# A change to a kernel

A Trainium2 kernel in raw Bass. Each change is traced through the code before it is run; then its result is given, and at the end why.

## The inputs

From the reference program:

~~~python
D_MODEL = 1024
BATCH = 1
SEQ = 512
DEPTH = 1
HEAD_DIM = 64
N_HEADS = D_MODEL // HEAD_DIM
SB_HEADS = N_HEADS // 4
SWA_HEADS = N_HEADS // 2
SWA_KV_HEADS = SWA_HEADS // 4
MOBA_HEADS = N_HEADS - SB_HEADS - SWA_HEADS
SB_W = SB_HEADS * HEAD_DIM
SWA_W = SWA_HEADS * HEAD_DIM
SWA_KV_W = SWA_KV_HEADS * HEAD_DIM
MOBA_W = MOBA_HEADS * HEAD_DIM
MIX_W = SB_W + SWA_W + MOBA_W
IN_W = 3 * SB_W + SWA_W + 2 * SWA_KV_W + 3 * MOBA_W
Q_BLOCK = 128
WINDOW = 128
MOBA_BLOCK = 256
MOBA_TOPK = 3
NUM_BUCKETS = 32
MAX_DISTANCE = 128
BIAS_HEADS = SWA_HEADS + MOBA_HEADS
N_EXPERTS = 32
TOP_K = 4
D_FF = D_MODEL
SWIGLU_LIMIT = 7.0
SWIGLU_ALPHA = 1.702
MOE_BLOCK = 256
EPS = 1e-6
NEG = -1e30
kernel_name = "hymba_style_sb_swa_moba_moe_trunk"
_drawn_inputs = setup_inputs
def setup_inputs(seed: int = 0) -> dict:
    key = jax.random.key(seed)
    ks = jax.random.split(key, 20)
    f32 = jnp.float32
    nrm = lambda k, shape, s: jax.random.normal(k, shape, f32) * s
    return {
        "x": nrm(ks[0], (BATCH, SEQ, D_MODEL), 1.0),
        "c": nrm(ks[1], (BATCH, D_MODEL), 1.0),
        "w_in": nrm(ks[2], (DEPTH, D_MODEL, IN_W), D_MODEL ** -0.5),
        "w_out": nrm(ks[3], (DEPTH, MIX_W, D_MODEL), MIX_W ** -0.5),
        "g_norm_mix": 1.0 + nrm(ks[4], (DEPTH, D_MODEL), 0.1),
        "g_norm_ffn": 1.0 + nrm(ks[5], (DEPTH, D_MODEL), 0.1),
        "g_group": 1.0 + nrm(ks[6], (DEPTH, MIX_W), 0.1),
        "w_mod": nrm(ks[7], (DEPTH, D_MODEL, 6 * D_MODEL), 0.5 * D_MODEL ** -0.5),
        "b_mod": nrm(ks[8], (DEPTH, 6 * D_MODEL), 0.02),
        "swa_sinks": nrm(ks[9], (DEPTH, SWA_HEADS), 1.0),
        "rel_bias": nrm(ks[10], (NUM_BUCKETS, BIAS_HEADS), 0.5),
        "w_router": nrm(ks[11], (DEPTH, D_MODEL, N_EXPERTS), D_MODEL ** -0.5),
        "b_router": nrm(ks[12], (DEPTH, N_EXPERTS), 0.01),
        "w_gate_up": nrm(ks[13], (DEPTH, N_EXPERTS, D_MODEL, 2 * D_FF), D_MODEL ** -0.5),
        "b_gate_up": nrm(ks[14], (DEPTH, N_EXPERTS, 2 * D_FF), 0.02),
        "w_down": nrm(ks[15], (DEPTH, N_EXPERTS, D_FF, D_MODEL), D_FF ** -0.5),
        "b_down": nrm(ks[16], (DEPTH, N_EXPERTS, D_MODEL), 0.02),
        "g_final": 1.0 + nrm(ks[17], (D_MODEL,), 0.1),
    }
def setup_inputs(seed=0):
    import zlib
    import numpy as np
    out = dict(_drawn_inputs(seed))
    spreads = {}
    factors = {'swa_sinks': 4.415, 'b_router': 5.638, 'b_gate_up': 8.0, 'b_down': 8.0}
    for name, (base, spread) in spreads.items():
        noise = np.random.default_rng([zlib.crc32(name.encode()), seed]).standard_normal(out[name].shape)
        drawn = base * np.exp(spread * noise) if base else spread * noise
        out[name] = __import__('jax').numpy.asarray(drawn.astype(out[name].dtype))
    for name, factor in factors.items():
        out[name] = (out[name] * factor).astype(out[name].dtype)
    return out
~~~

## The kernel

This version passes the check below. Parts that the changes do not touch are left out, as marked.

~~~python
from contextlib import ExitStack
import numpy as np
import concourse.bass as bass
from concourse import mybir
F32 = mybir.dt.float32
F32R = mybir.dt.float32r
I32 = mybir.dt.int32
U32 = mybir.dt.uint32
ALU = mybir.AluOpType
ACT = mybir.ActivationFunctionType
AX = mybir.AxisListType.X
P = 128
D = 1024
T = 512
NT = T // P
C = D // P
HD = 64
E = 32
TOPK = 4
BUCKETS = 32
EPS = 1e-6
NEG = -1e30
LIMIT = 7.0
ALPHA = 1.702
MAX_TILES = T * TOPK // P + E - 1
BAND = 384
SB_Q, SB_K, SB_V, SW_Q, SW_K, SW_V, MB_Q, MB_K, MB_V, IN_W = 0, 256, 512, 768, 1280, 1408, 1536, 1792, 2048, 2304
Q_COLS = [SB_Q, SB_Q + P, SB_K, SB_K + P, *range(SW_Q, SW_K, P), SW_K, MB_Q, MB_Q + P, MB_K, MB_K + P]
UNITS = [("sb", 0), ("sw", 0), ("mb", 0), ("sw", 1), ("sb", 1), ("sw", 2), ("mb", 1), ("sw", 3),
         ("sb", 2), ("sw", 4), ("mb", 2), ("sw", 5), ("sb", 3), ("sw", 6), ("mb", 3), ("sw", 7)]
SOFT_UNITS = sum(kind != "sb" for kind, _ in UNITS)
ROWS = [("gt1", 2), ("sc2", 4), ("sh2", 3), ("gt2", 5)]
RING = 6
CHUNKS = 12
# ... lines 35 to 47 left out
def build(nc, x, c, w_in, w_out, g_mix, g_ffn, g_group, w_mod, b_mod, sinks, table, w_router, b_router,
          w_gate_up, b_gate_up, w_down, b_down, g_final, onehot, masks, out):
    band_dram = nc.dram_tensor("band_dram", (12, P, BAND), F32, kind="Internal").ap()
    h2_dram = nc.dram_tensor("h2_dram", (T, D), F32, kind="Internal").ap()
    ys = nc.dram_tensor("ys", (T * TOPK, D), F32, kind="Internal").ap()
    ctx = ExitStack()
    with ctx:
        BASE = 16896
        def at(name, kb, shape, dt=F32):
            return nc.alloc_sbuf_tensor_at(name, shape, dt, offset=BASE + int(kb * 1024))
        def sem(name):
            return ctx.enter_context(nc.semaphore(name))
        PS = ctx.enter_context(nc.psum_tensor("PS", [P, 8, 512], F32))
        PSF = PS[:].rearrange("p b n -> p (b n)")
        X = at("X", 0, [P, NT, D])
        RINGB = at("RINGB", 16, [P, RING, 2048])
        WIN = at("WIN", 16, [P, C, IN_W])
        WOUT = at("WOUT", 32, [P, C, D])
        MERG = at("MERG", 64, [P, NT, D])
        UB1 = [at("UA1", 176, [P, 2048]), at("UB1", 184, [P, 2048])]
        UB2 = [at("UA2", 80, [P, 2048]), at("UB2", 16, [P, 2048])]
        BROW = at("BROW", 24, [1, 2, 512])
        ROW = {"sc2": at("SC2", 88, [P, D]), "sh2": at("SH2", 92, [P, D]),
               "gt1": at("GT1", 196, [P, D]), "gt2": at("GT2", 200, [P, D])}
        MB = at("MB", 96, [P, 2, C, 512])
        QKT = at("QKT", 128, [P, 13, T])
        KSW = at("KSW", 28, [P, T])
        V = at("V", 154, [P, NT, 640])
        HT = at("HT", 164, [P, C, T])
        XN = at("XN", 180, [P, NT, D])
        BT = at("BT", 164, [P, 12, 256])
        CSB = at("CSB", 192, [P, C, P])
        MT = at("MT", 128, [P, C, T])
        MTF = MT[:].rearrange("p c t -> p (c t)").rearrange("p (t d) -> p t d", t=NT)
        XN2 = at("XN2", 64, [P, NT, D])
        H2T = at("H2T", 96, [P, C, T])
        BW = at("BW", 164, [64, 3 * D])
        BHT = at("BHT", 176, [64, 3 * D], F32R)
        BR = at("BR", 144, [64, 3 * D], F32R)
        WH = at("WH", 64, [P, 3, 2048], F32R)
        WL = at("WL", 88, [P, 3, 2048], F32R)
        XG = at("XG", 176, [P, D])
        XH = at("XH", 156, [P, C, P], F32R)
        XL = at("XL", 160, [P, C, P], F32R)
        AH = at("AH", 164, [P, 2, 4, P], F32R)
        AL = at("AL", 168, [P, 2, 4, P], F32R)
        Y = at("Y", 172, [P, D])
        GC = at("GC", 180, [P, 512])
        UC = at("UC", 182, [P, 512])
        SG = at("SG", 184, [P, 512])
        AC = at("AC", 186, [P, 2, 512])
        TOKF = at("TOKF", 190, [P, 2, 48])
        TOKC = at("TOKC", 190.5, [P, 2], I32)
        ROWC = at("ROWC", 190.53125, [P, 2], I32)
        SEL = at("SEL", 192, [64, P], F32R)
        TOKV = at("TOKV", 192.5, [P, NT * TOPK])
        ROWV = at("ROWV", 192.5625, [P, NT * TOPK])
        TILEV = at("TILEV", 192.625, [P, 48])
        IOTA = at("IOTA", 193, [P, P])
        ID2 = at("ID2", 193.5, [64, E])
        WJ = at("WJ", 193.75, [P, NT, 8])
        TILE_E = at("TILE_E", 194.0625, [1, 48], I32)
        LAST = at("LAST", 194.25, [1, 8], I32)
        WR = at("WR", 194.5, [P, C, E])
        BRT = at("BRT", 195.5, [P, E])
        ID = at("ID", 204, [P, P])
        NTRI = at("NTRI", 204.5, [P, P])
        NONE_ = at("NONE", 205, [P, P])
        ONES = at("ONES", 205.5, [P, P])
        SLT = at("SLT", 206, [P, P])
        SMALL = at("SMALL", 206.5, [P, 216])
        BANDH = at("BANDH", 88, [BUCKETS, BAND])
        BANDM = at("BANDM", 89.5, [12, BAND])
        BANDS = at("BANDS", 91, [12, BAND])
        GFFN = at("GFFN", 96, [P, D])
        TMP = [at("TMP0", 100, [P, D]), at("TMP1", 104, [P, D])]
        RT = at("RT", 156, [P, 32, P])
        def rt(a, b=0, t=NT):
            return RT[:, a, 0:b or P].rearrange("p (t e) -> p t e", t=t)
        L, M8, IF, LM, EXPJ = rt(0), rt(1, 32), rt(3, 32), rt(4, 32), rt(5, 32)
        I8 = RT[:, 2, 0:32].bitcast(U32).rearrange("p (t e) -> p t e", t=NT)
        OH = RT[:, 6:10, :].rearrange("p b (j e) -> p b j e", e=E)
        MK2, MK3, SLOT, MASK = rt(10), rt(11), rt(12), rt(16)
        SUM4 = RT[:, 13, 0:NT]
        CNT, TL, TSTART = RT[:, 13, 32:64], RT[:, 13, 64:96], RT[:, 13, 96:128]
        TEND = [RT[:, 14, 0:32], RT[:, 14, 32:64]]
        SJ = RT[:, 14, 64:80].rearrange("p (t j) -> p t j", t=NT)
        TE = RT[0:1, 14, 80:128]
        IOTAE = RT[:, 15, 0:E]
        IOTA48 = RT[0:1, 15, 64:112]
        TT = RT[0:1, 17:29, :].rearrange("p b n -> p (b n)").rearrange("p (i e) -> p i e", e=E)
        GR = at("GR", 16, [P, NT, TOPK, D])
        PAST = at("PAST", 112, [P, NT * TOPK, 48])
        INT = at("INT", 115, [P, NT * TOPK, 48])
        WHO = at("WHO", 118, [P, NT * TOPK, 2, 48])
        SLOTS = at("SLOTS", 124, [P, NT * TOPK, P])
        TA = at("TA", 132, [P, NT * TOPK])
        MA = at("MA", 132.0625, [P, NT * TOPK])
        EMPTY = at("EMPTY", 132.125, [P, 48])
        AC2 = at("AC2", 96, [P, NT, D])
        GF = at("GF", 112, [P, D])
        FJ = at("FJ", 116, [P, NT, D])
        _o = [0]
        def small(n):
            _o[0] += n
            return SMALL[:, _o[0] - n:_o[0]]
        cT, cS, gmixc, ggrc, bsc, bsh = (small(C) for _ in range(6))
        G1, SH1 = small(C), small(C)
        ss, rs = small(4), small(4)
        gss, grs = small(12), small(12)
        sinkb = small(8)
        farb = small(4)
        mx = [small(4), small(4)]
        negm = [small(4), small(4)]
        den = [small(4), small(4)]
        esink = [small(4), small(4)]
        rden = [small(4), small(4)]
        sg = small(C)
        BANDT = small(12)[0:BUCKETS]
        consts = sem("consts")
        x_in, c_in, win_in, band_in = sem("x_in"), sem("c_in"), sem("win_in"), sem("band_in")
        swap_in = sem("swap_in")
        wout_in, wr_in, bias_in, misc_in = sem("wout_in"), sem("wr_in"), sem("bias_in"), sem("misc_in")
        mod_in = [sem("mod_in0"), sem("mod_in1")]
        act_step, dve_step, pool_step = sem("act_step"), sem("dve_step"), sem("pool_step")
        mod_used, rows_kept = sem("mod_used"), sem("rows_kept")
        dve_mean, slots_ready, g_ffn_in, iotas, sum_ready = (sem("dve_mean"), sem("slots_ready"), sem("g_ffn_in"),
                                                          sem("iotas"), sem("sum_ready"))
        c_silu, c_wide = sem("c_silu"), sem("c_wide")
        squares, roots, xn_ready = sem("squares"), sem("roots"), sem("xn_ready")
        turned, kept = sem("turned"), sem("kept")
        proj_done, q_kept, v_kept = sem("proj_done"), sem("q_kept"), sem("v_kept")
        band_done, band_kept, band_out = sem("band_done"), sem("band_kept"), sem("band_out")
        scores_done, set_free, pv_done = sem("scores_done"), sem("set_free"), sem("pv_done")
        logs_ready, drop_ready, drop_masked = sem("logs_ready"), sem("drop_ready"), sem("drop_masked")
# ... lines 183 to 202 left out
        x_v = x[0].rearrange("(t p) d -> p t d", p=P)
        out_v = out[0].rearrange("(t p) d -> p t d", p=P)
        wmod_v = w_mod[0].rearrange("(p k) (v h n) -> v h p k n", p=P, v=6, h=2)
        bmod_v = b_mod[0].rearrange("(v h a n) -> v h a n", v=6, h=2, a=1)
        gu_v = w_gate_up.rearrange("l e (p k) (g h n) -> (l e) h p (k g) n", p=P, g=2, h=2)
        down_v = w_down.rearrange("l e (h p q r) n -> (l e) h q p (r n)", h=2, p=P, q=2)
        def col8(v):
            return v.rearrange("(p k) -> p k", k=C)
        def rep(v, n):
            return v.rearrange("(a n) -> a n", a=1).broadcast_to([P, n])
        def nth(u, *kinds):
            return sum(k in kinds for k, _ in UNITS[:u + 1])
        def sb_blocks():
            return [(qt, kt) for qt in range(NT) for kt in range(qt + 1)]
        def sw_blocks():
            return [(qt, kt) for qt in range(NT) for kt in ((qt - 1, qt) if qt else (0,))]
        @block.sync
        def _(sp):
            sp.dma_start(cT, col8(c[0])).then_inc(c_in, 16)
            sp.dma_start(gmixc, col8(g_mix[0])).then_inc(c_in, 16)
            sp.dma_start(bsh, col8(b_mod[0, 0:D])).then_inc(c_in, 16)
            sp.dma_start(bsc, col8(b_mod[0, D:2 * D])).then_inc(c_in, 16)
            sp.dma_start(X[:], x_v).then_inc(x_in, 16)
            def mod_chunk(n, v, h, row):
                b = n % 2
                if n >= 2:
                    sp.wait_ge(mod_used, n - 1)
                sp.dma_start(MB[:, b], wmod_v[v, h]).then_inc(mod_in[b], 16)
                if row:
                    sp.dma_start(BROW[0:1, b, :], bmod_v[v, h]).then_inc(mod_in[b], 16)
            n = 0
            for v in (1, 0):
                for h in range(2):
                    mod_chunk(n, v, h, False)
                    n += 1
            sp.dma_start(WIN[:], w_in[0].rearrange("(p k) n -> p k n", p=P)).then_inc(win_in, 16)
            sp.dma_start(ggrc, col8(g_group[0])).then_inc(misc_in, 16)
            sp.dma_start(sinkb, sinks[0:1, :].broadcast_to([P, 8])).then_inc(misc_in, 16)
            sp.dma_start(farb, table[31:32, 8:12].broadcast_to([P, 4])).then_inc(misc_in, 16)
            sp.wait_ge(proj_done, 21)
            sp.wait_ge(q_kept, 9)
            for p0 in (0, 64):
                sp.dma_start(KSW[p0:p0 + 64, :], QKT[64 - p0:128 - p0, 8, :]).then_inc(swap_in, 16)
            for _, v in ROWS:
                for h in range(2):
                    mod_chunk(n, v, h, True)
                    n += 1
            sp.wait_ge(band_out, 16)
            sp.dma_start(BT[:], bass.AP(band_dram.tensor, P - 1, [[BAND - 1, P], [P * BAND, 12], [1, 256]])).then_inc(band_in, 16)
            sp.dma_start(WOUT[:], w_out[0].rearrange("(p k) n -> p k n", p=P)).then_inc(wout_in, 16)
            sp.wait_ge(mod_used, 12)
            sp.dma_start(GFFN[:], rep(g_ffn[0], D)).then_inc(g_ffn_in, 16)
            sp.dma_start(WR[:], w_router[0].rearrange("(p k) e -> p k e", p=P)).then_inc(wr_in, 16)
            sp.dma_start(BRT[:], b_router[0:1, :].broadcast_to([P, E])).then_inc(wr_in, 16)
            sp.wait_ge(set_free, len(UNITS))
            for k in range(2):
                sp.dma_start(BW[32 * k:32 * k + 32, 0:2 * D], b_gate_up[0]).then_inc(bias_in, 16)
# ... lines 260 to 310 left out
        @block.tensor
        def _(pe):
            pe.wait_ge(consts, 1)
            def turn(src, j, bank):
                for t in range(NT):
                    last = pe.transpose(PS[:, bank, t * P:(t + 1) * P], src[:, t, j:D:C], ID[:])
                last.then_inc(turned, 1)
            pe.wait_ge(xn_ready, NT)
            for j in range(6):
                turn(XN, j, j)
            pe.wait_ge(band_in, 48)
            pe.matmul(PS[0:12, 6, 0:BAND], BANDT, BANDH[:], start=True, stop=True).then_inc(band_done, 1)
            pe.wait_ge(c_silu, 1)
            n = 0
            for v in range(2):
                for h in range(2):
                    b = n % 2
                    pe.wait_ge(mod_in[b], 16 * (n // 2 + 1))
                    for j in range(C):
                        for k in range(C):
                            mm = pe.matmul(PS[64 * h:64 * h + 64, 7, C * v + j:C * v + j + 1],
                                           MB[:, b, k, j:512:C], cS[:, k:k + 1], start=(k == 0), stop=(k == C - 1))
                    mm.then_inc(mod_used, 1)
                    n += 1
            for j in range(6, C):
                pe.wait_ge(kept, j - 5)
                turn(XN, j, j % 6)
            pe.wait_ge(win_in, 16)
            pe.wait_ge(kept, C)
            def bank_free(n):
                if n >= 19:
                    pe.wait_ge(v_kept, n - 18)
                elif n >= 6:
                    pe.wait_ge(q_kept, n - 5)
            n = 0
            for blk in range(13):
                bank_free(n)
                for k in range(C):
                    lhs = WIN[:, k, Q_COLS[blk]:Q_COLS[blk] + P]
                    mm = pe.matmul(PS[:, n % 6, :], lhs, HT[:, k, :], start=(k == 0), stop=(k == C - 1))
                mm.then_inc(proj_done, 1)
                n += 1
            for t in range(NT):
                bank_free(n)
                for col, width, o in ((SB_V, 256, 0), (SW_V, P, 256)):
                    for k in range(C):
                        mm = pe.matmul(PS[:, n % 6, o:o + width], HT[:, k, t * P:(t + 1) * P],
                                       WIN[:, k, col:col + width], start=(k == 0), stop=(k == C - 1))
                mm.then_inc(proj_done, 1)
                n += 1
                bank_free(n)
                for k in range(C):
                    mm = pe.matmul(PS[:, n % 6, 0:256], HT[:, k, t * P:(t + 1) * P],
                                   WIN[:, k, MB_V:MB_V + 256], start=(k == 0), stop=(k == C - 1))
                mm.then_inc(proj_done, 1)
                n += 1
            pe.wait_ge(c_wide, 1)
            n = 4
            for r in range(len(ROWS)):
                for h in range(2):
                    b = n % 2
                    pe.wait_ge(mod_in[b], 32 + 32 * ((n - 4) // 2 + 1))
                    if n >= 6:
                        pe.wait_ge(rows_kept, n - 5)
                    for k in range(C):
                        mm = pe.matmul(PS[:, 6 + b, :], CSB[:, k, :], MB[:, b, k, :], start=(k == 0), stop=False)
                    mm = pe.matmul(PS[:, 6 + b, :], ONES[0:1, :], BROW[0:1, b, :], start=False, stop=True)
                    mm.then_inc(mod_used, 1)
                    n += 1
            pe.wait_ge(q_kept, 13)
            pe.wait_ge(v_kept, 8)
            pe.wait_ge(swap_in, 32)
            pe.wait_ge(rows_kept, 8)
            def q_k(kind, h):
                p0 = 64 * (h % 2)
                if kind == "sb":
                    return QKT[p0:p0 + 64, h // 2, :], QKT[p0:p0 + 64, 2 + h // 2, :]
                if kind == "mb":
                    return QKT[p0:p0 + 64, 9 + h // 2, :], QKT[p0:p0 + 64, 11 + h // 2, :]
                k = QKT[p0:p0 + 64, 8, :] if h // 4 == h % 2 else KSW[p0:p0 + 64, :]
                return QKT[p0:p0 + 64, 4 + h // 2, :], k
            def scores(u):
# ... lines 393 to 496 left out
            def turn_rows(n):
                pe.wait_ge(gathered, n * 16)
                for j in range(C):
                    mm = pe.transpose(PS[:, j // 4, (j % 4) * P:(j % 4 + 1) * P], XG[:, j:D:C], ID[:])
                mm.then_inc(rows_turned, 1)
# ... lines 502 to 512 left out
            def turn_act(h, n):
                pe.wait_ge(act_ready, n)
                for r in range(4):
                    mm = pe.transpose(PS[:, 2 + 2 * h, r * P:(r + 1) * P], AC[:, h, r:512:4], ID[:])
                mm.then_inc(act_turned, 1)
            def gate_up(i, k0, h, n, turned_half=None):
                for q in range(4):
                    if q == 3 and turned_half is not None:
                        turn_act(*turned_half)
                    chunk(i, k0 + q, XH, XL, 2 + 2 * h, (2 * q, 2 * q + 1), q == 0, False)
                for g in range(2):
                    o = g * D + h * 512
                    mm = pe.matmul(PS[:, 2 + 2 * h + g, :], SEL[:], BR[:, o:o + 512], start=False, stop=True,
                                   skip_group_check=True)
                mm.then_inc(gu_done, 1)
# ... lines 528 to 560 left out
        def _(act):
            done = [0]
            def step(ins):
                done[0] += 1
                ins.then_inc(act_step, 1)
                act.wait_ge(act_step, done[0])
            act.dma_start(BANDH[:], onehot).then_inc(band_in, 16)
            act.dma_start(BANDT, table).then_inc(band_in, 16)
            act.dma_start(BANDM[:], masks).then_inc(band_in, 16)
            act.wait_ge(c_in, 64)
            act.activation(sg, cT, ACT.Sigmoid).then_inc(roots, 1)
            def norm_sums(src, n, junk):
                for t in range(NT):
                    last = act.activation(junk[:, t, :], src[:, t, :], ACT.Square, accum_out=ss[:, t:t + 1])
                last.then_inc(squares, 1)
                act.wait_ge(dve_mean, n)
                act.activation(rs, rs, ACT.Sqrt).then_inc(roots, 1)
            act.wait_ge(x_in, 16)
            norm_sums(X, 1, XN)
            act.wait_ge(band_kept, 1)
            act.dma_start(band_dram, BANDS[:].unsqueeze(1).broadcast_to([12, P, BAND])).then_inc(band_out, 16)
            for n in range(13, 21):
                act.wait_ge(proj_done, n + 1)
                t, part = divmod(n - 13, 2)
                if part == 0:
                    act.activation(V[:, t, 0:384], PS[:, n % 6, 0:384], ACT.Copy).then_inc(v_kept, 1)
# ... lines 587 to 589 left out
            def first(u):
                kind, h = UNITS[u]
                s = u % 2
                s0 = 4 * s
                a, b = UB1[s], UB2[s]
                if kind == "sb":
                    act.wait_ge(scores_done, u + 1)
                    av = a[:].rearrange("p (t n) -> p t n", t=NT)
                    for t in range(NT):
                        last = act.activation(av[:, t, t * P:T], PS[:, s0 + t, t * P:T], ACT.Abs)
                    step(last)
                    for t in range(NT):
                        last = act.activation(av[:, t, t * P:T], av[:, t, t * P:T], ACT.Exp, scale=-1.0)
                    step(last)
                    for t in range(NT):
                        last = act.activation(av[:, t, t * P:T], av[:, t, t * P:T], ACT.Ln, bias=1.0)
                    last.then_inc(logs_ready, 1)
                else:
                    act.wait_ge(max_ready, nth(u, "sw", "mb"))
                    wide = 256 if kind == "sw" else T
                    av = a[:, 0:NT * wide].rearrange("p (t n) -> p t n", t=NT)
                    for t in range(NT):
                        lo, hi = ((0 if t else P), 256) if kind == "sw" else (0, (t + 1) * P)
                        last = act.activation(av[:, t, lo:hi], av[:, t, lo:hi], ACT.Exp, bias=negm[s][:, t:t + 1],
                                              accum_out=den[s][:, t:t + 1])
                    if kind == "sw":
                        last = act.activation(esink[s], negm[s], ACT.Exp, bias=sinkb[:, h:h + 1])
                    last.then_inc(probs_ready, 1)
            def second(u):
# ... lines 619 to 628 left out
                else:
                    act.wait_ge(probs_turned, nth(u, "sw", "mb"))
                    b0, n = (s0 + 2, 7) if kind == "sw" else (s0, 10)
                    act.activation(b[:, 0:n * P], PSF[:, b0 * 512:b0 * 512 + n * P], ACT.Copy).then_inc(pt_kept, 1)
            first(0)
            for u in range(len(UNITS)):
                if u + 1 < len(UNITS):
                    first(u + 1)
                second(u)
            act.wait_ge(set_free, len(UNITS))
            for g, (o, w) in enumerate(((0, 256), (256, 512), (768, 256))):
                for t in range(NT):
# ... lines 641 to 652 left out
            def hi(i, k):
                slot, b = (4 + k) % RING, (4 + k) % 3
                act.wait_ge(ring_in[slot], i * 32 + 16 * ((4 + k) // RING + 1))
                if not (isinstance(i, int) and 4 + CHUNKS * i + k < 3):
                    act.wait_ge(pe_chunk, i * CHUNKS + (k + 2))
                act.activation(WH[:, b, :], RINGB[:, slot, :], ACT.Copy).then_inc(hi_done, 1)
            def sig(n):
                act.wait_ge(gate_ready, n)
                act.activation(SG[:], GC[:], ACT.Sigmoid, scale=ALPHA).then_inc(sig_ready, 1)
            def keep_turned(h, n):
                act.wait_ge(act_turned, n)
                act.activation(AH[:, h].rearrange("p r m -> p (r m)"), PS[:, 2 + 2 * h, :], ACT.Copy
                               ).then_inc(ah_ready, 1)
            def keep_gathered(n):
                act.wait_ge(rows_turned, n)
                act.activation(XH[:].rearrange("p j m -> p (j m)"), PSF[:, 0:D], ACT.Copy).then_inc(xh_ready, 1)
            def keep_y(i, k):
                act.wait_ge(pe_chunk, i * CHUNKS + (k + 5))
                act.wait_ge(y_stored, i * 16)
                act.activation(Y[:], PSF[:, 6 * 512:8 * 512], ACT.Copy).then_inc(y_kept, 1)
            for k in range(-4, -1):
                hi(0, k)
# ... lines 675 to 716 left out
        def _(v):
            done = [0]
            def step(ins):
                done[0] += 1
                ins.then_inc(dve_step, 1)
                v.wait_ge(dve_step, done[0])
            v.wait_ge(roots, 1)
            v.tensor_tensor(cS, cT, sg, ALU.mult).then_inc(c_silu, 1)
            def rows_normed(n_sq, n_mean, n_root, src, dst):
                v.wait_ge(squares, n_sq)
                v.tensor_scalar(rs, ss, 1.0 / D, EPS, ALU.mult, ALU.add).then_inc(dve_mean, 1)
                v.wait_ge(roots, n_root)
                step(v.reciprocal(rs, rs))
                for t in range(NT):
                    v.tensor_scalar(dst[:, t, :], src[:, t, :], rs[:, t:t + 1], None, ALU.mult).then_inc(xn_ready, 1)
            rows_normed(1, 1, 2, X, XN)
            v.wait_ge(mod_used, 4)
            step(v.tensor_tensor(G1, PS[:, 7, 0:C], bsc, ALU.add))
            v.tensor_tensor(SH1, PS[:, 7, C:2 * C], bsh, ALU.add)
            step(v.scalar_tensor_tensor(out=G1, in0=G1, scalar=1.0, in1=gmixc, op0=ALU.add, op1=ALU.mult))
            for j in range(C):
                v.wait_ge(turned, j + 1)
                v.tensor_scalar(HT[:, j, :], PS[:, j % 6, :], G1[:, j:j + 1], SH1[:, j:j + 1], ALU.mult, ALU.add
                                ).then_inc(kept, 1)
            v.wait_ge(band_done, 1)
            v.wait_ge(band_in, 48)
            v.tensor_tensor(BANDS[:], PS[0:12, 6, 0:BAND], BANDM[:], ALU.add).then_inc(band_kept, 1)
            for n in range(13):
                v.wait_ge(proj_done, n + 1)
                q = n in (0, 1, 4, 5, 6, 7, 9, 10)
                v.tensor_scalar(QKT[:, n, :], PS[:, n % 6, :], HD ** -0.5 if q else 1.0, None, ALU.mult
                                ).then_inc(q_kept, 1)
            v.wait_ge(proj_done, 13)
            v.wait_ge(band_out, 16)
            v.tensor_copy(CSB[:], cS.unsqueeze(2).broadcast_to([P, C, P])).then_inc(c_wide, 1)
            for n, (name, _) in enumerate(ROWS):
                for h in range(2):
                    v.wait_ge(mod_used, 4 + 2 * n + h + 1)
                    v.tensor_scalar(ROW[name][:, h * 512:(h + 1) * 512], PS[:, 6 + h, :],
                                    1.0 if name == "sc2" else 0.0, None, ALU.add).then_inc(rows_kept, 1)
            v.wait_ge(band_in, 64)
            v.wait_ge(misc_in, 48)
            def first(u):
                kind, h = UNITS[u]
                s = u % 2
                s0 = 4 * s
                a, b = UB1[s], UB2[s]
                if kind == "sb":
                    v.wait_ge(logs_ready, nth(u, "sb"))
                    av = a[:].rearrange("p (t n) -> p t n", t=NT)
                    bv = b[:].rearrange("p (t n) -> p t n", t=NT)
                    for t in range(NT):
                        last = v.scalar_tensor_tensor(out=bv[:, t, t * P:T], in0=PS[:, s0 + t, t * P:T], scalar=0.0,
                                                      in1=av[:, t, t * P:T], op0=ALU.max, op1=ALU.add)
                    last.then_inc(drop_ready, 1)
                    return
                v.wait_ge(scores_done, u + 1)
                if kind == "sw":
                    av = a[:, 0:NT * 256].rearrange("p (t n) -> p t n", t=NT)
                    pv = PSF[:, s0 * 512:s0 * 512 + NT * 256].rearrange("p (t n) -> p t n", t=NT)
                    v.tensor_tensor(av[:, 0, P:256], pv[:, 0, P:256], BT[:, h, P:256], ALU.add)
                    step(v.tensor_tensor(av[:, 1:NT, :], pv[:, 1:NT, :],
                                         BT[:, h, :].unsqueeze(1).broadcast_to([P, NT - 1, 256]), ALU.add))
                    v.tensor_reduce(mx[s][:, 0:1], av[:, 0, P:256], AX, ALU.max)
                    step(v.tensor_reduce(mx[s][:, 1:NT], av[:, 1:NT, :], AX, ALU.max))
                    v.tensor_scalar(negm[s], mx[s], sinkb[:, h:h + 1], -1.0, ALU.max, ALU.mult).then_inc(max_ready, 1)
                else:
                    av = a[:].rearrange("p (t n) -> p t n", t=NT)
                    for t in range(NT):
                        lo = max(t - 1, 0) * P
                        last = v.tensor_tensor(av[:, t, lo:(t + 1) * P], PS[:, s0 + t, lo:(t + 1) * P],
                                               BT[:, 8 + h, (0 if t else P):256], ALU.add)
                        if t >= 2:
                            last = v.tensor_scalar(av[:, t, 0:lo], PS[:, s0 + t, 0:lo], farb[:, h:h + 1], None, ALU.add)
                    step(last)
                    for t in range(NT):
                        last = v.tensor_reduce(mx[s][:, t:t + 1], av[:, t, 0:(t + 1) * P], AX, ALU.max)
                    step(last)
                    v.tensor_scalar(negm[s], mx[s], -1.0, None, ALU.mult).then_inc(max_ready, 1)
            def last_of(u):
                kind, h = UNITS[u]
# ... lines 798 to 810 left out
                else:
                    v.tensor_tensor(MERG[:, :, o:o + HD], src, rden[s].unsqueeze(2).broadcast_to([P, NT, HD]),
                                    ALU.mult).then_inc(set_free, 1)
            first(0)
            for u in range(len(UNITS)):
# ... lines 816 to 829 left out
            for j in range(C):
                v.wait_ge(turned, C + j + 1)
                v.tensor_scalar(MT[:, j, :], PS[:, j % 6, :], ggrc[:, j:j + 1], None, ALU.mult).then_inc(kept, 1)
            for t in range(NT):
                v.wait_ge(wout_done, t + 1)
# ... lines 835 to 843 left out
            step(v.tensor_tensor(ROW["sc2"][:], ROW["sc2"][:], GFFN[:], ALU.mult))
            v.wait_ge(squares, 3)
            v.tensor_scalar(rs, ss, 1.0 / D, EPS, ALU.mult, ALU.add).then_inc(dve_mean, 1)
            v.wait_ge(roots, 4)
            step(v.reciprocal(rs, rs))
            for t in range(NT):
                step(v.scalar_tensor_tensor(out=XN2[:, t, :], in0=X[:, t, :], scalar=rs[:, t:t + 1],
                                            in1=ROW["sc2"][:], op0=ALU.mult, op1=ALU.mult))
                v.tensor_tensor(XN2[:, t, :], XN2[:, t, :], ROW["sh2"][:], ALU.add).then_inc(xn_ready, 1)
            for j in range(C):
                v.wait_ge(turned, 2 * C + j + 1)
# ... lines 855 to 863 left out
            step(last)
            v.tensor_tensor(LM, M8, M8[:, :, 0:1].broadcast_to([P, NT, 8]), ALU.subtract).then_inc(max_ready, 1)
            step(v.tensor_copy(IF, I8))
            v.wait_ge(iotas, 1)
# ... lines 868 to 896 left out
            v.tensor_scalar(TILE_E[:], TE, float(E - 1), None, ALU.min)
            v.tensor_scalar(LAST[0:1, 0:1], tend[0:1, E - 1:E], -1.0, None, ALU.add).then_inc(routed, 1)
            NC = NT * TOPK
            sjf = SJ.rearrange("p t j -> p (t j)")
# ... lines 901 to 919 left out
            def lo(i, k):
                slot, b = (4 + k) % RING, (4 + k) % 3
                v.wait_ge(hi_done, i * CHUNKS + (4 + k + 1))
                v.tensor_tensor(WL[:, b, :], RINGB[:, slot, :], WH[:, b, :].bitcast(F32), ALU.subtract
                                ).then_inc(lo_done, 1)
            def clip(h, n, first_=False):
                v.wait_ge(gu_done, n)
                if not first_:
                    v.wait_ge(act_ready, n - 1)
                b = 2 + 2 * h
                v.tensor_scalar(GC[:], PS[:, b, :], LIMIT, None, ALU.min).then_inc(gate_ready, 1)
                v.tensor_scalar(UC[:], PS[:, b + 1, :], LIMIT + 1.0, 1.0 - LIMIT, ALU.min, ALU.max).then_inc(up_ready, 1)
            def keep_turned(h, n):
                v.wait_ge(ah_ready, n)
                v.tensor_tensor(AL[:, h].rearrange("p r m -> p (r m)"), PS[:, 2 + 2 * h, :],
                                AH[:, h].rearrange("p r m -> p (r m)").bitcast(F32), ALU.subtract).then_inc(al_ready, 1)
            def keep_gathered(n):
                v.wait_ge(xh_ready, n)
                v.tensor_tensor(XL[:].rearrange("p j m -> p (j m)"), PSF[:, 0:D],
                                XH[:].rearrange("p j m -> p (j m)").bitcast(F32), ALU.subtract).then_inc(xl_ready, 1)
# ... lines 940 to 975 left out
            for t in range(NT):
# ... lines 977 to 983 left out
                v.wait_ge(squares, 4 + t)
                v.tensor_scalar(rs[:, t:t + 1], ss[:, t:t + 1], 1.0 / D, EPS, ALU.mult, ALU.add).then_inc(dve_mean, 1)
                v.wait_ge(roots, 5 + t)
                step(v.reciprocal(rs[:, t:t + 1], rs[:, t:t + 1]))
                v.scalar_tensor_tensor(out=AC2[:, t, :], in0=AC2[:, t, :], scalar=rs[:, t:t + 1], in1=GF[:],
                                       op0=ALU.mult, op1=ALU.mult).then_inc(final_ready, 1)
        @block.gpsimd
        def _(g):
            done = [0]
            def step(ins):
                done[0] += 1
                ins.then_inc(pool_step, 1)
                g.wait_ge(pool_step, done[0])
            for m, val in ((ID, 0.0), (NTRI, -1.0), (NONE_, -1.0), (ONES, 1.0), (SLT, 1.0)):
                last = g.memset(m[:], val)
            step(last)
            g.affine_select(out=ID[:], in_=ID[:], compare_op=ALU.not_equal, fill=1.0, base=0,
# ... lines 1001 to 1003 left out
            g.affine_select(out=SLT[:], in_=SLT[:], compare_op=ALU.is_gt, fill=0.0, base=0,
                            pattern=[[1, P]], channel_multiplier=-1).then_inc(consts, 1)
            def keep_past(buf):
                ap = bass.AP(buf[:].tensor, 0, [[2048, P], [T + P, NT], [1, P]])
                return g.affine_select(out=ap, in_=ap, compare_op=ALU.is_gt, fill=0.0, base=0,
                                       pattern=[[0, NT], [1, P]], channel_multiplier=-1)
            def first(u):
                if UNITS[u][0] == "sb":
                    g.wait_ge(drop_ready, nth(u, "sb"))
                    keep_past(UB2[u % 2]).then_inc(drop_masked, 1)
            def second(u):
                if UNITS[u][0] == "sb":
                    g.wait_ge(stick_ready, nth(u, "sb"))
                    keep_past(UB1[u % 2]).then_inc(stick_masked, 1)
            first(0)
            for u in range(len(UNITS)):
                if u + 1 < len(UNITS):
                    first(u + 1)
                second(u)
            g.wait_ge(set_free, len(UNITS))
            g.wait_ge(mod_used, 12)
            g.iota(IOTAE, pattern=[[1, E]], base=0, channel_multiplier=0, allow_small_or_imprecise_dtypes=True)
            g.iota(IOTA48, pattern=[[1, 48]], base=0, channel_multiplier=0, allow_small_or_imprecise_dtypes=True)
# ... lines 1027 to 1035 left out
            g.iota(TILEV[:], pattern=[[P, 48]], base=P, channel_multiplier=0,
                   allow_small_or_imprecise_dtypes=True).then_inc(iotas, 1)
            g.wait_ge(routed, 1)
            last_tile = g.value_load(LAST[0:1, 0:1], min_val=15, max_val=MAX_TILES - 1)
            def gather(i, n):
                if n is not None:
                    g.tensor_copy(TOKC[:, 0:1], TOKF[:, 0, bass.ds(i, 1)]).then_inc(idx_step, 1)
                    g.wait_ge(h2_out, 16 * NT)
                    g.wait_ge(idx_step, n)
                g.indirect_dma_start(XG[:], None, h2_dram,
                                     bass.IndirectOffsetOnAxis(ap=TOKC[:, 0:1], axis=0),
                                     bounds_check=T - 1, oob_is_err=False).then_inc(gathered, 16)
            def scatter(i):
                g.wait_ge(y_kept, i + 1)
                g.tensor_copy(ROWC[:, 0:1], TOKF[:, 1, bass.ds(i, 1)]).then_inc(row_step, 1)
                g.wait_ge(h2_out, 16 * NT)
                g.wait_ge(row_step, i + 1)
                g.indirect_dma_start(ys, bass.IndirectOffsetOnAxis(ap=ROWC[:, 0:1], axis=0), Y[:], None,
                                     bounds_check=T * TOPK - 1, oob_is_err=False).then_inc(y_stored, 16)
            def selector(e):
                g.tensor_copy(SEL[:], ID2[:, bass.ds(e, 1)].broadcast_to([64, P])).then_inc(sel_ready, 1)
            def gated(h, n):
                g.wait_ge(up_ready, n)
                g.wait_ge(gate_ready, n)
                g.tensor_tensor(UC[:], UC[:], GC[:], ALU.mult).then_inc(gated_up, 1)
                g.wait_ge(gated_up, n)
                g.wait_ge(sig_ready, n)
                g.tensor_tensor(AC[:, h], UC[:], SG[:], ALU.mult).then_inc(act_ready, 1)
            e = g.value_load(TILE_E[0:1, 0:1], min_val=0, max_val=E - 1)
            selector(e)
# ... lines 1066 to 1086 left out
_INS = ["x", "c", "w_in", "w_out", "g_norm_mix", "g_norm_ffn", "g_group", "w_mod", "b_mod", "swa_sinks", "rel_bias",
        "w_router", "b_router", "w_gate_up", "b_gate_up", "w_down", "b_down", "g_final"]
def kernel(**inputs):
# ... lines 1090 to 1096 left out
    for name, a in given.items():
        a = np.ascontiguousarray(a)
        arrays[f"in_{name}"] = a
        args.append(nc.dram_tensor(f"in_{name}", a.shape, mybir.dt.from_np(a.dtype), kind="ExternalInput").ap())
    out = nc.dram_tensor("out_dram", (1, T, D), F32, kind="ExternalOutput").ap()
# ... lines 1102 to 1105 left out
~~~

## The check

Each version is built for the chip and then run in the instruction-level simulator with its race detector on. The run must end, and the outputs must be finite and agree with the reference within bounds. A version can fail by a data race, a semaphore race, a deadlock, NaN or inf, wrong values, a read of memory that it has not written, or a refusal by the build. The simulator fills memory that was never written with NaN and refuses most reads of bytes that still belong to an earlier tile.

## Change 1, to the kernel above

~~~diff
--- before.py
+++ after.py
@@ -66,17 +66,16 @@
         MERG = at("MERG", 64, [P, NT, D])
         UB1 = [at("UA1", 176, [P, 2048]), at("UB1", 184, [P, 2048])]
         UB2 = [at("UA2", 80, [P, 2048]), at("UB2", 16, [P, 2048])]
-        BROW = at("BROW", 24, [1, 2, 512])
         ROW = {"sc2": at("SC2", 88, [P, D]), "sh2": at("SH2", 92, [P, D]),
                "gt1": at("GT1", 196, [P, D]), "gt2": at("GT2", 200, [P, D])}
         MB = at("MB", 96, [P, 2, C, 512])
         QKT = at("QKT", 128, [P, 13, T])
-        KSW = at("KSW", 28, [P, T])
+        KSW = at("KSW", 192, [P, T])
         V = at("V", 154, [P, NT, 640])
         HT = at("HT", 164, [P, C, T])
         XN = at("XN", 180, [P, NT, D])
         BT = at("BT", 164, [P, 12, 256])
-        CSB = at("CSB", 192, [P, C, P])
+        COL = [at("COL_SC", 164, [P, D]), at("COL_SH", 168, [P, D])]
         MT = at("MT", 128, [P, C, T])
         MTF = MT[:].rearrange("p c t -> p (c t)").rearrange("p (t d) -> p t d", t=NT)
         XN2 = at("XN2", 64, [P, NT, D])
@@ -116,9 +115,9 @@
         ONES = at("ONES", 205.5, [P, P])
         SLT = at("SLT", 206, [P, P])
         SMALL = at("SMALL", 206.5, [P, 216])
-        BANDH = at("BANDH", 88, [BUCKETS, BAND])
-        BANDM = at("BANDM", 89.5, [12, BAND])
-        BANDS = at("BANDS", 91, [12, BAND])
+        BANDH = at("BANDH", 172, [BUCKETS, BAND])
+        BANDM = at("BANDM", 173.5, [12, BAND])
+        BANDS = at("BANDS", 175, [12, BAND])
         GFFN = at("GFFN", 96, [P, D])
         TMP = [at("TMP0", 100, [P, D]), at("TMP1", 104, [P, D])]
         RT = at("RT", 156, [P, 32, P])
@@ -151,7 +150,7 @@
         def small(n):
             _o[0] += n
             return SMALL[:, _o[0] - n:_o[0]]
-        cT, cS, gmixc, ggrc, bsc, bsh = (small(C) for _ in range(6))
+        cT, cS, gmixc, ggrc = (small(C) for _ in range(4))
         G1, SH1 = small(C), small(C)
         ss, rs = small(4), small(4)
         gss, grs = small(12), small(12)
@@ -165,7 +164,8 @@
         sg = small(C)
         BANDT = small(12)[0:BUCKETS]
         consts = sem("consts")
-        x_in, c_in, win_in, band_in = sem("x_in"), sem("c_in"), sem("win_in"), sem("band_in")
+        x_in, c_in, band_in = sem("x_in"), sem("c_in"), sem("band_in")
+        win_in = [sem(f"win_in{s}") for s in range(3)]
         swap_in = sem("swap_in")
         wout_in, wr_in, bias_in, misc_in = sem("wout_in"), sem("wr_in"), sem("bias_in"), sem("misc_in")
         mod_in = [sem("mod_in0"), sem("mod_in1")]
@@ -173,7 +173,8 @@
         mod_used, rows_kept = sem("mod_used"), sem("rows_kept")
         dve_mean, slots_ready, g_ffn_in, iotas, sum_ready = (sem("dve_mean"), sem("slots_ready"), sem("g_ffn_in"),
                                                           sem("iotas"), sem("sum_ready"))
-        c_silu, c_wide = sem("c_silu"), sem("c_wide")
+        c_silu, zeroed, mod_bias = sem("c_silu"), sem("zeroed"), sem("mod_bias")
+        summed, totals = sem("summed"), sem("totals")
         squares, roots, xn_ready = sem("squares"), sem("roots"), sem("xn_ready")
         turned, kept = sem("turned"), sem("kept")
         proj_done, q_kept, v_kept = sem("proj_done"), sem("q_kept"), sem("v_kept")
@@ -203,13 +204,14 @@
         x_v = x[0].rearrange("(t p) d -> p t d", p=P)
         out_v = out[0].rearrange("(t p) d -> p t d", p=P)
         wmod_v = w_mod[0].rearrange("(p k) (v h n) -> v h p k n", p=P, v=6, h=2)
-        bmod_v = b_mod[0].rearrange("(v h a n) -> v h a n", v=6, h=2, a=1)
+        bmod_v = b_mod[0].rearrange("(v a n) -> v a n", v=6, a=1)
         gu_v = w_gate_up.rearrange("l e (p k) (g h n) -> (l e) h p (k g) n", p=P, g=2, h=2)
         down_v = w_down.rearrange("l e (h p q r) n -> (l e) h q p (r n)", h=2, p=P, q=2)
         def col8(v):
             return v.rearrange("(p k) -> p k", k=C)
         def rep(v, n):
             return v.rearrange("(a n) -> a n", a=1).broadcast_to([P, n])
+        SUMS = [(1, COL[0]), (0, COL[1])] + [(v, ROW[name]) for name, v in ROWS]
         def nth(u, *kinds):
             return sum(k in kinds for k, _ in UNITS[:u + 1])
         def sb_blocks():
@@ -220,34 +222,31 @@
         def _(sp):
             sp.dma_start(cT, col8(c[0])).then_inc(c_in, 16)
             sp.dma_start(gmixc, col8(g_mix[0])).then_inc(c_in, 16)
-            sp.dma_start(bsh, col8(b_mod[0, 0:D])).then_inc(c_in, 16)
-            sp.dma_start(bsc, col8(b_mod[0, D:2 * D])).then_inc(c_in, 16)
             sp.dma_start(X[:], x_v).then_inc(x_in, 16)
-            def mod_chunk(n, v, h, row):
+            sp.wait_ge(zeroed, 1)
+            for v, buf in SUMS:
+                sp.dma_start(buf[0:1, :], bmod_v[v]).then_inc(mod_bias, 16)
+            def mod_chunk(n):
                 b = n % 2
                 if n >= 2:
                     sp.wait_ge(mod_used, n - 1)
-                sp.dma_start(MB[:, b], wmod_v[v, h]).then_inc(mod_in[b], 16)
-                if row:
-                    sp.dma_start(BROW[0:1, b, :], bmod_v[v, h]).then_inc(mod_in[b], 16)
-            n = 0
-            for v in (1, 0):
-                for h in range(2):
-                    mod_chunk(n, v, h, False)
-                    n += 1
-            sp.dma_start(WIN[:], w_in[0].rearrange("(p k) n -> p k n", p=P)).then_inc(win_in, 16)
+                sp.dma_start(MB[:, b], wmod_v[SUMS[n // 2][0], n % 2]).then_inc(mod_in[b], 16)
+            for n in range(4):
+                mod_chunk(n)
+            for part in range(3):
+                sp.dma_start(WIN[:, :, part * 768:(part + 1) * 768],
+                             w_in[0].rearrange("(p k) n -> p k n", p=P)[:, :, part * 768:(part + 1) * 768]
+                             ).then_inc(win_in[part], 16)
             sp.dma_start(ggrc, col8(g_group[0])).then_inc(misc_in, 16)
             sp.dma_start(sinkb, sinks[0:1, :].broadcast_to([P, 8])).then_inc(misc_in, 16)
             sp.dma_start(farb, table[31:32, 8:12].broadcast_to([P, 4])).then_inc(misc_in, 16)
-            sp.wait_ge(proj_done, 21)
+            for n in range(4, 12):
+                mod_chunk(n)
             sp.wait_ge(q_kept, 9)
             for p0 in (0, 64):
                 sp.dma_start(KSW[p0:p0 + 64, :], QKT[64 - p0:128 - p0, 8, :]).then_inc(swap_in, 16)
-            for _, v in ROWS:
-                for h in range(2):
-                    mod_chunk(n, v, h, True)
-                    n += 1
             sp.wait_ge(band_out, 16)
+            sp.wait_ge(proj_done, 21)
             sp.dma_start(BT[:], bass.AP(band_dram.tensor, P - 1, [[BAND - 1, P], [P * BAND, 12], [1, 256]])).then_inc(band_in, 16)
             sp.dma_start(WOUT[:], w_out[0].rearrange("(p k) n -> p k n", p=P)).then_inc(wout_in, 16)
             sp.wait_ge(mod_used, 12)
@@ -311,6 +310,8 @@
         @block.tensor
         def _(pe):
             pe.wait_ge(consts, 1)
+            pe.wait_ge(band_in, 48)
+            pe.matmul(PS[0:12, 6, 0:BAND], BANDT, BANDH[:], start=True, stop=True).then_inc(band_done, 1)
             def turn(src, j, bank):
                 for t in range(NT):
                     last = pe.transpose(PS[:, bank, t * P:(t + 1) * P], src[:, t, j:D:C], ID[:])
@@ -318,24 +319,15 @@
             pe.wait_ge(xn_ready, NT)
             for j in range(6):
                 turn(XN, j, j)
-            pe.wait_ge(band_in, 48)
-            pe.matmul(PS[0:12, 6, 0:BAND], BANDT, BANDH[:], start=True, stop=True).then_inc(band_done, 1)
-            pe.wait_ge(c_silu, 1)
-            n = 0
             for v in range(2):
-                for h in range(2):
-                    b = n % 2
-                    pe.wait_ge(mod_in[b], 16 * (n // 2 + 1))
-                    for j in range(C):
-                        for k in range(C):
-                            mm = pe.matmul(PS[64 * h:64 * h + 64, 7, C * v + j:C * v + j + 1],
-                                           MB[:, b, k, j:512:C], cS[:, k:k + 1], start=(k == 0), stop=(k == C - 1))
-                    mm.then_inc(mod_used, 1)
-                    n += 1
+                pe.wait_ge(summed, v + 1)
+                for j in range(C):
+                    mm = pe.matmul(PS[:, 7, C * v + j:C * v + j + 1], COL[v][:, j:D:C], ONES[:, 0:1],
+                                   start=True, stop=True)
+            mm.then_inc(totals, 1)
             for j in range(6, C):
                 pe.wait_ge(kept, j - 5)
                 turn(XN, j, j % 6)
-            pe.wait_ge(win_in, 16)
             pe.wait_ge(kept, C)
             def bank_free(n):
                 if n >= 19:
@@ -344,6 +336,8 @@
                     pe.wait_ge(q_kept, n - 5)
             n = 0
             for blk in range(13):
+                if blk in (0, 4, 9):
+                    pe.wait_ge(win_in[(0, 4, 9).index(blk)], 16)
                 bank_free(n)
                 for k in range(C):
                     lhs = WIN[:, k, Q_COLS[blk]:Q_COLS[blk] + P]
@@ -364,23 +358,17 @@
                                    WIN[:, k, MB_V:MB_V + 256], start=(k == 0), stop=(k == C - 1))
                 mm.then_inc(proj_done, 1)
                 n += 1
-            pe.wait_ge(c_wide, 1)
-            n = 4
-            for r in range(len(ROWS)):
+            for r, (name, _) in enumerate(ROWS):
+                pe.wait_ge(summed, r + 3)
+                if r >= 1:
+                    pe.wait_ge(rows_kept, r)
                 for h in range(2):
-                    b = n % 2
-                    pe.wait_ge(mod_in[b], 32 + 32 * ((n - 4) // 2 + 1))
-                    if n >= 6:
-                        pe.wait_ge(rows_kept, n - 5)
-                    for k in range(C):
-                        mm = pe.matmul(PS[:, 6 + b, :], CSB[:, k, :], MB[:, b, k, :], start=(k == 0), stop=False)
-                    mm = pe.matmul(PS[:, 6 + b, :], ONES[0:1, :], BROW[0:1, b, :], start=False, stop=True)
-                    mm.then_inc(mod_used, 1)
-                    n += 1
+                    mm = pe.matmul(PS[:, 6 + h, :], ONES[:], ROW[name][:, h * 512:(h + 1) * 512], start=True, stop=True)
+                mm.then_inc(totals, 1)
             pe.wait_ge(q_kept, 13)
             pe.wait_ge(v_kept, 8)
             pe.wait_ge(swap_in, 32)
-            pe.wait_ge(rows_kept, 8)
+            pe.wait_ge(rows_kept, 4)
             def q_k(kind, h):
                 p0 = 64 * (h % 2)
                 if kind == "sb":
@@ -567,7 +555,7 @@
             act.dma_start(BANDH[:], onehot).then_inc(band_in, 16)
             act.dma_start(BANDT, table).then_inc(band_in, 16)
             act.dma_start(BANDM[:], masks).then_inc(band_in, 16)
-            act.wait_ge(c_in, 64)
+            act.wait_ge(c_in, 32)
             act.activation(sg, cT, ACT.Sigmoid).then_inc(roots, 1)
             def norm_sums(src, n, junk):
                 for t in range(NT):
@@ -722,6 +710,9 @@
                 v.wait_ge(dve_step, done[0])
             v.wait_ge(roots, 1)
             v.tensor_tensor(cS, cT, sg, ALU.mult).then_inc(c_silu, 1)
+            v.wait_ge(band_done, 1)
+            v.wait_ge(band_in, 48)
+            v.tensor_tensor(BANDS[:], PS[0:12, 6, 0:BAND], BANDM[:], ALU.add).then_inc(band_kept, 1)
             def rows_normed(n_sq, n_mean, n_root, src, dst):
                 v.wait_ge(squares, n_sq)
                 v.tensor_scalar(rs, ss, 1.0 / D, EPS, ALU.mult, ALU.add).then_inc(dve_mean, 1)
@@ -730,30 +721,41 @@
                 for t in range(NT):
                     v.tensor_scalar(dst[:, t, :], src[:, t, :], rs[:, t:t + 1], None, ALU.mult).then_inc(xn_ready, 1)
             rows_normed(1, 1, 2, X, XN)
-            v.wait_ge(mod_used, 4)
-            step(v.tensor_tensor(G1, PS[:, 7, 0:C], bsc, ALU.add))
-            v.tensor_tensor(SH1, PS[:, 7, C:2 * C], bsh, ALU.add)
-            step(v.scalar_tensor_tensor(out=G1, in0=G1, scalar=1.0, in1=gmixc, op0=ALU.add, op1=ALU.mult))
+            def add_chunk(n):
+                buf = SUMS[n // 2][1][:, n % 2 * 512:(n % 2 + 1) * 512]
+                v.wait_ge(mod_in[n % 2], 16 * (n // 2 + 1))
+                if n % 2 == 0:
+                    v.wait_ge(mod_bias, 16 * len(SUMS))
+                for k in range(C):
+                    last = v.scalar_tensor_tensor(out=buf, in0=MB[:, n % 2, k, :], scalar=cS[:, k:k + 1], in1=buf,
+                                                  op0=ALU.mult, op1=ALU.add)
+                    if k < C - 1:
+                        step(last)
+                last.then_inc(mod_used, 1)
+                if n % 2:
+                    v.wait_ge(mod_used, n + 1)
+                    v.sem_inc(summed, 1)
+            for n in range(4):
+                add_chunk(n)
+            v.wait_ge(totals, 1)
+            v.tensor_copy(SH1, PS[:, 7, C:2 * C])
+            step(v.scalar_tensor_tensor(out=G1, in0=PS[:, 7, 0:C], scalar=1.0, in1=gmixc, op0=ALU.add, op1=ALU.mult))
+            v.wait_ge(band_out, 16)
             for j in range(C):
                 v.wait_ge(turned, j + 1)
                 v.tensor_scalar(HT[:, j, :], PS[:, j % 6, :], G1[:, j:j + 1], SH1[:, j:j + 1], ALU.mult, ALU.add
                                 ).then_inc(kept, 1)
-            v.wait_ge(band_done, 1)
-            v.wait_ge(band_in, 48)
-            v.tensor_tensor(BANDS[:], PS[0:12, 6, 0:BAND], BANDM[:], ALU.add).then_inc(band_kept, 1)
             for n in range(13):
                 v.wait_ge(proj_done, n + 1)
                 q = n in (0, 1, 4, 5, 6, 7, 9, 10)
                 v.tensor_scalar(QKT[:, n, :], PS[:, n % 6, :], HD ** -0.5 if q else 1.0, None, ALU.mult
                                 ).then_inc(q_kept, 1)
-            v.wait_ge(proj_done, 13)
-            v.wait_ge(band_out, 16)
-            v.tensor_copy(CSB[:], cS.unsqueeze(2).broadcast_to([P, C, P])).then_inc(c_wide, 1)
+                if n >= 1 and n <= 8:
+                    add_chunk(n + 3)
             for n, (name, _) in enumerate(ROWS):
-                for h in range(2):
-                    v.wait_ge(mod_used, 4 + 2 * n + h + 1)
-                    v.tensor_scalar(ROW[name][:, h * 512:(h + 1) * 512], PS[:, 6 + h, :],
-                                    1.0 if name == "sc2" else 0.0, None, ALU.add).then_inc(rows_kept, 1)
+                v.wait_ge(totals, n + 2)
+                v.tensor_scalar(ROW[name][:], PSF[:, 6 * 512:8 * 512], 1.0 if name == "sc2" else 0.0, None, ALU.add
+                                ).then_inc(rows_kept, 1)
             v.wait_ge(band_in, 64)
             v.wait_ge(misc_in, 48)
             def first(u):
@@ -994,6 +996,9 @@
                 done[0] += 1
                 ins.then_inc(pool_step, 1)
                 g.wait_ge(pool_step, done[0])
+            for _, buf in SUMS:
+                last = g.memset(buf[:], 0.0)
+            last.then_inc(zeroed, 1)
             for m, val in ((ID, 0.0), (NTRI, -1.0), (NONE_, -1.0), (ONES, 1.0), (SLT, 1.0)):
                 last = g.memset(m[:], val)
             step(last)
~~~

### Trace

1. The hunks, in order.
   - Buffers: BROW and CSB go. KSW moves from 28 to 192. COL_SC is at 164 and COL_SH at 168.
   - BANDH, BANDM and BANDS move to 172, 173.5 and 175.
   - `bsc` and `bsh` leave SMALL.
   - `win_in` becomes three semaphores. `c_wide` goes; `zeroed`, `mod_bias`, `summed` and `totals` arrive.
   - `bmod_v` becomes one row per v, and `SUMS` lists six (v, buffer) pairs.
   - SP: two bias loads go, six row loads come, twelve chunks lose their BROW loads, WIN comes in three parts, and `proj_done` 21 moves below the KSW copies.
   - PE: the band matmul moves to the front, the weight matvecs become column sums against ONES, `win_in` is waited for per part, and the rows become ONES sums in banks 6 and 7.
   - ACT: `c_in` 64 becomes 32.
   - DVE: BANDS moves up, `add_chunk` does the products, and `rows_kept` counts 4 instead of 8.
   - Pool: six memsets and `zeroed`.

2. Address map in KiB. WIN is 8*2304*4 bytes = 72, so 16 to 88; SC2 is 88 to 92, SH2 92 to 96, MB 96 to 128, QKT 128 to 154, V 154 to 164, HT 164 to 180, XN 180 to 196, GT1 196 to 200, GT2 200 to 204. COL fills 164 to 172, BANDH 172 to 173.5, BANDM 173.5 to 175, BANDS 175 to 176.5. Among buffers live at the start nothing overlaps: SC2 begins where WIN ends, and the band buffers have left 88. HT later covers COL and the band buffers, and KSW (192 to 194) lies on XN's last tile. Both need ordering, taken below.

3. Zeroing and bias. Pool runs six memsets and increments `zeroed` on the last. Can an earlier memset still be writing when SP passes `zeroed` 1? The Trainium skill's GPSIMD page says each core runs its share of instructions in turn and an instruction completes only when all eight cores have finished. Core by core, the earlier memsets precede the last, on the same partitions, so 1 covers all six. SP then loads `buf[0:1, :]` six times, 96 in all. DVE waits for `16 * len(SUMS)` = 96, the full sum, so no partial mix of completions can satisfy it.

4. Chunk counting. Chunk n uses slot n % 2 and adds 16 to `mod_in[n % 2]`; DVE waits for 16, 16, 32, 32, ..., 96, 96. Chunk 2 waits for `mod_used` 1, chunk 6 for 5, chunk 11 for 10. Each is the count after chunk n-2 has been read, so each `mod_in` semaphore has one DMA in flight. All increments of `mod_used` now come from DVE, twelve in total, matching the later `mod_used` 12 waits in SP and Pool.

5. Inside `add_chunk`. Each k reads and writes `buf` in place. For k = 0 to 6 `step(last)` waits for completion; k = 7 increments `mod_used`. Is the read after write on the same engine covered? Yes, seven times by `step`. The next chunk uses the other 512 columns. After an odd n, `v.wait_ge(mod_used, n + 1)` precedes `v.sem_inc(summed, 1)`, so this standalone increment does not rely on mere dispatch; the even half completed earlier on the same FIFO. The operands are SBUF tensors from partition 0, with a [P,1] scalar `cS[:, k:k + 1]`. `cS` was written long before, and `step(v.reciprocal(rs, rs))` waits on a later DVE instruction before the first chunk.

6. Values. w_mod row 8p + k meets `cS[p, k]`, since both use "(p k)". The buffer at partition p then holds a partial sum, with the bias in partition 0 only. For COL, `COL[v][:, j:D:C]` is a [128,128] stationary operand whose column m is feature 8m + j; against `ONES[:, 0:1]` it gives [128,1] in column C*v + j. COL[0] holds v = 1, the scale, and COL[1] the shift, matching G1 = (scale + 1) * gmix and SH1. For the rows, ONES [128,128] against [128,512] repeats the column sum in every output partition, bias once, and sc2 still gains 1.0.

7. Could starting many groups in bank 7 spoil sums? Each output column is a complete single matmul. By the skill's PSUM page `first_mm` clears written bits and not data, and no later matmul accumulates there, so the sums stand.

8. Startup waits, for a cycle. DVE now waits for `band_done` before `rows_normed`. PE needs only `consts` and `band_in` 48; Pool supplies the first without waiting on DVE, and ACT issues the three DMAs first. ACT runs its squares on X, which SP sent before its `zeroed` wait. After `dve_mean` and the root, ACT waits for `band_kept` 1, already given, and writes band_dram. PE turns j = 0 to 5, waits for `summed` 1 and 2, and increments `totals`. DVE needs no further PE turns before that. The chain is open-ended.

9. HT over COL and the band buffers. DVE writes HT after `totals` 1 and `band_out` 16. The first says PE's column reads are complete, matmuls finishing in order; the second says the DMA read of BANDS has landed. BANDH's reader is covered by `band_done`, and BANDM's only reader, DVE's BANDS addition, by `band_kept`, which ACT waits for before it issues the `band_out` DMA. SH1 precedes the stepped G1 operation on the FIFO, so both scalars are ready for j = 0.

10. Is any bank shared by PE and DVE at one time? Bank 6 is read for BANDS before `band_kept`; PE next writes it for the rows, after `summed` 3, later on DVE. Bank 7 is read for G1 and SH1 before `kept`, and PE has waited for `kept` 8 before the rows. Turn j = 6 reuses bank 0 after `kept` 1, j = 7 bank 1 after `kept` 2. Row r >= 1 waits for `rows_kept` r, and DVE for `totals` n + 2: 2, 3, 4, 5. The scores start after `rows_kept` 4. No overlap remains.

11. WIN parts cover 0-768, 768-1536 and 1536-2304. Blocks 0 to 3 read columns 0 to 511; blocks 4 to 8 read 768 to 1407; blocks 9 to 12 start at 1536. V reads 512-767, 1408-1535 and 2048-2303, after all three waits. Every column has its wait.

12. The interleaved projection loop. DVE at n = 1 runs chunk 4, at n = 4 chunk 7, at n = 8 chunk 11. SP has issued WIN before chunk 4 and stops only on `mod_used`. Chunk 11 needs chunk 9, done at n = 6, which needs `proj_done` 7; PE's block 6 needs `q_kept` 1 and `win_in[1]`, both available. PE blocks on `q_kept` and the `win_in` parts, and DVE on blocks already due and on the chunks' `mod_in` loads. This closes without a cycle.

13. KSW at 192. SP copies after `q_kept` 9, which implies `proj_done` 9, and PE reached blocks only after turning XN at j = 7. Block 8 is the ninth `q_kept`, so the source is written. PE waits for `swap_in` 32 before the scores. UB1 ends at 192, WR starts at 194.5, and the visible iotas at 193 follow `set_free` 16. V and HT, still in use during the copy, end below 192.

14. The moved `proj_done` 21 wait still stands before BT (over HT at 164 to 176) and WOUT (over WIN). GFFN over MB follows `mod_used` 12, which is DVE's last chunk read. `c_in` 32 equals its two remaining DMAs, and `gmixc` is covered because DVE waits for `roots` 1 after it. `c_silu` now has no printed waiter, which is harmless. Lines left out could name removed buffers or semaphores; they are not guessed at. The Trainium skill does not say anything of `sem_inc`.

15. Weighing. No printed line leaves an access unordered, a wait short or a sum wrong. The riskiest access is HT over COL and BANDS, closed by `v.wait_ge(totals, 1)` and `v.wait_ge(band_out, 16)`. Next is the separate `summed` increment, closed by `v.wait_ge(mod_used, n + 1)`. The forecast is a pass; the remaining doubt is the builder's view of `sem_inc` and the omitted lines.

Verdict before the run: it passes the check (chance of passing: 86 in 100).

### Result

The version passed the check.

## Why change 1 passed

A near version deadlocked:

~~~text
DeadlockException: Deadlock detected!
simulate(): machine quiescent with 49 timeline(s) still parked — deadlock:
  core 0 I-143: parked on SemWait { wait: SyncWait { sync_type: semaphore, id: 117, ant_name: Some("mod_used"), wait_mode: sem_ge_imm, wait_value: Some(1), wait_reg: None }, receive_overhead_ns: 0 }
  core 0 I-1815: parked on SemWait { wait: SyncWait { sync_type: semaphore, id: 119, ant_name: Some("dve_mean"), wait_mode: sem_ge_imm, wait_value: Some(1), wait_reg: None }, receive_overhead_ns: 8 }
[cut]
~~~

From that version to this one:

~~~diff
--- before.py
+++ after.py
@@ -311,4 +311,6 @@
         def _(pe):
             pe.wait_ge(consts, 1)
+            pe.wait_ge(band_in, 48)
+            pe.matmul(PS[0:12, 6, 0:BAND], BANDT, BANDH[:], start=True, stop=True).then_inc(band_done, 1)
             def turn(src, j, bank):
                 for t in range(NT):
@@ -318,6 +320,4 @@
             for j in range(6):
                 turn(XN, j, j)
-            pe.wait_ge(band_in, 48)
-            pe.matmul(PS[0:12, 6, 0:BAND], BANDT, BANDH[:], start=True, stop=True).then_inc(band_done, 1)
             for v in range(2):
                 pe.wait_ge(summed, v + 1)
~~~

The easiest place to break was the order of the band matmul on PE. DVE now runs `v.wait_ge(band_done, 1)` before `rows_normed(1, 1, 2, X, XN)`, so `band_done` must not depend on anything `rows_normed` produces. In the passing version PE issues the band matmul before `pe.wait_ge(xn_ready, NT)`. It needs only `consts` and `band_in` 48, which Pool and ACT's three loads supply.

In the near version the matmul stood after `pe.wait_ge(xn_ready, NT)` and six turns. PE waited for `xn_ready` at `NT`, whose first `NT` increments DVE gives inside `rows_normed`; DVE waited for `band_done`, which only that matmul increments. The printed message fits: one timeline is parked on `dve_mean` 1, which DVE gives at the start of `rows_normed`, and another on `mod_used` 1, SP's wait before chunk 2, which DVE gives in `add_chunk` after it. PE's and DVE's own parked lines are cut, but the differing lines, with the printed waits, produce exactly this cycle.

The deciding rule comes from the code: each engine takes its stream in order, so a wait must not sit ahead of the work that lets its partner satisfy it. The base kernel kept the BANDS addition after `rows_normed`, which made the late matmul safe there.

The trace in hindsight. Step 8 decided it: "PE needs only `consts` and `band_in` 48" is the fact that keeps the startup chain open, though step 15 named the HT overlap as riskiest.

Step 13 is false in "the visible iotas at 193 follow `set_free` 16": the printed iota into this area writes TILEV, at 192.625, and no printed line fills IOTA at 193. The ordering by `g.wait_ge(set_free, len(UNITS))`, 16, holds for TILEV.

Step 1 is false in "twelve chunks lose their BROW loads": only eight did, chunks 4 to 11, since the first four were called with `False` and loaded no BROW row. The other counts agree, such as 96 for `mod_bias` and `mod_used` twelve times. The run settles the doubts over `sem_inc` and left-out names for the build and simulator; nothing was run on a chip. Step 14 left the omitted lines unguessed.

To carry over. When a wait is moved earlier on one engine, check that the instruction satisfying it, on the other engine, does not stand behind a wait for something the first engine produces only later.
